# Rework of the right-hand column sums and of the last rows' partial sums and loads in the nested prefix-sum diagonal kernel

A Trainium2 kernel in Tile, reviewed for correctness before it was run.

## The reference

~~~python
import numpy as np
def setup_inputs():
    B, H, W = 4, 4224, 4224
    return {"x": np.random.randn(B, H, W).astype(np.float32)}
def reference(x):
    B, H, W = x.shape
    ps = np.cumsum(np.cumsum(x, axis=1), axis=2)
    N = min(H, W)
    diag = np.diagonal(ps, axis1=1, axis2=2)
    return np.cumsum(diag, axis=1).astype(np.float32)
import numpy as _np_drawn
_drawn = setup_inputs
def setup_inputs():
    _np_drawn.random.seed(240568524)
    return _drawn()
~~~

## The kernel before

This version passed the check below.

~~~python
from contextlib import ExitStack
import concourse.bass as bass
import concourse.tile as tile
from concourse import bass_utils, mybir
from concourse._compat import with_exitstack
FP32 = mybir.dt.float32
BF16 = mybir.dt.bfloat16
I32 = mybir.dt.int32
AX = mybir.AxisListType
ALU = mybir.AluOpType
ACT = mybir.ActivationFunctionType
@with_exitstack
def kernel_body(
    ctx: ExitStack,
    tc: tile.TileContext,
    x: bass.AP,
    out: bass.AP,
):
    nc = tc.nc
    B, H, W = x.shape
    N = H
    P = 128
    F = 3
    F2 = 2 * F
    GW = P * F
    NG = N // GW
    LB = B - 1
    LG = NG - 1
    T0 = LG * GW
    TB = N - P
    NBUF = 3
    NS = NG // 2
    consts = ctx.enter_context(tc.tile_pool(name="consts", bufs=1))
    strips = ctx.enter_context(tc.tile_pool(name="strips", bufs=NBUF))
    mup = ctx.enter_context(tc.tile_pool(name="mup", bufs=1))
    dumpool = ctx.enter_context(tc.tile_pool(name="dump", bufs=1))
    smalls = ctx.enter_context(tc.tile_pool(name="smalls", bufs=2))
    last = ctx.enter_context(tc.tile_pool(name="last", bufs=1))
    psum_d = ctx.enter_context(
        tc.tile_pool(name="psum_d", bufs=2, space=bass.MemoryType.PSUM)
    )
    psum_s = ctx.enter_context(
        tc.tile_pool(name="psum_s", bufs=1, space=bass.MemoryType.PSUM)
    )
    ctx.enter_context(tc.manual_schedule())
    HC = 528
    src_a = x[LB, T0:TB, :].rearrange("(h p) w -> p h w", p=P)
    head = last.tile([P, 2, HC], FP32, name="head")
    nc.sync.dma_start(out=head, in_=src_a[:, :, N - HC : N])
    def strip_tile():
        return strips.tile([P, F2, N], BF16, name="strip")
    def load_rows(o, b, r0):
        f = o.shape[1]
        nc.gpsimd.dma_start(
            out=o, in_=x[b, r0 : r0 + f * P, :].rearrange("(p f) w -> p f w", f=f)
        )
    prefetched = []
    for i in range(NBUF):
        t = strip_tile()
        load_rows(t, 0, i * F2 * P)
        prefetched.append(t)
    sel = consts.tile([P, 2 * NG - 1], BF16, name="sel")
    nc.vector.memset(sel, 0.0)
    nc.vector.memset(sel[:, NG - 1 : NG], 1.0)
    def upper_mask(f):
        um = consts.tile([P, f, f * P], BF16, name=f"um{f}")
        nc.vector.memset(um, 1.0)
        nc.gpsimd.affine_select(
            out=um,
            in_=um,
            compare_op=ALU.is_gt,
            fill=0.0,
            base=0,
            pattern=[[-1, f], [1, f * P]],
            channel_multiplier=-f,
        )
        return um
    sel_f = consts.tile([P, 2 * NG - 1], FP32, name="sel_f")
    nc.vector.tensor_copy(out=sel_f, in_=sel)
    um6 = upper_mask(F2)
    um3 = upper_mask(F)
    um1 = consts.tile([P, GW], BF16, name="um1")
    nc.vector.memset(um1, 1.0)
    nc.gpsimd.affine_select(
        out=um1,
        in_=um1,
        compare_op=ALU.is_gt,
        fill=0.0,
        base=0,
        pattern=[[1, GW]],
        channel_multiplier=-1,
    )
    ident = consts.tile([P, P], FP32, name="ident")
    nc.vector.memset(ident, 1.0)
    nc.gpsimd.affine_select(
        out=ident,
        in_=ident,
        compare_op=ALU.is_equal,
        fill=0.0,
        base=0,
        pattern=[[-1, P]],
        channel_multiplier=1,
    )
    HP = P // 2
    halves = consts.tile([P, HP], FP32, name="halves")
    nc.vector.tensor_add(out=halves, in0=ident[:, :HP], in1=ident[:, HP:])
    ones_row = consts.tile([NG, GW], FP32, name="ones_row")
    nc.vector.memset(ones_row, 1.0)
    def counted(name, rows, width, pieces):
        ti = consts.tile([P, GW], I32, name="counted")[:rows, :width]
        for c0, c1, base, step, cm in pieces:
            nc.gpsimd.iota(
                ti[:, c0:c1],
                pattern=[[step, c1 - c0]],
                base=base,
                channel_multiplier=cm,
            )
        tf = consts.tile([rows, width], FP32, name=name)
        nc.gpsimd.tensor_copy(out=tf, in_=ti)
        return tf
    to_end = counted("to_end", NG, GW, [(0, GW, GW, -1, 0)])
    def between_groups(name, turned):
        t0 = 1 if turned else 0
        earlier = consts.tile([NG, NG], FP32, name="earlier" + name)
        nc.gpsimd.memset(earlier, 1.0)
        pieces = [(t0, NG, -GW * (1 - t0), GW, -GW)]
        if turned:
            pieces.append((0, 1, GW * LG, GW, -GW))
        apart = counted("apart" + name, NG, NG, pieces)
        for t in (earlier, apart):
            nc.gpsimd.affine_select(
                out=t[:, t0:NG],
                in_=t[:, t0:NG],
                compare_op=ALU.is_gt,
                fill=0.0,
                base=t0,
                pattern=[[1, NG - t0]],
                channel_multiplier=-1,
            )
            if turned:
                nc.gpsimd.memset(t[0:1, :], 0.0)
        return earlier, apart
    order_whole = between_groups("_w", False)
    order_last = between_groups("_l", True)
    weights = counted("weights", P, GW, [(0, GW, 1, 1, -1)])
    nc.gpsimd.affine_select(
        out=weights,
        in_=weights,
        compare_op=ALU.is_ge,
        fill=0.0,
        base=0,
        pattern=[[1, GW]],
        channel_multiplier=-1,
    )
    R = P // 4
    steps = consts.tile([P, P], I32, name="steps")
    nc.gpsimd.iota(steps, pattern=[[4, P]], base=7, channel_multiplier=-1)
    nc.vector.tensor_single_scalar(
        out=steps, in_=steps, scalar=2, op=ALU.arith_shift_right
    )
    weights4 = consts.tile([P, P], FP32, name="weights4")
    nc.vector.tensor_scalar_max(out=weights4, in0=steps, scalar1=0.0)
    ident_h = consts.tile([P, P], BF16, name="ident_h")
    nc.vector.tensor_copy(out=ident_h, in_=ident)
    def matmul(o, lhsT, rhs, start=False):
        nc.tensor.matmul(
            o, lhsT=lhsT, rhs=rhs, start=start, stop=False, skip_group_check=True
        )
    def matmul_on(o, lhsT, rhs):
        te = nc.tensor
        te.add_instruction(
            mybir.InstMatmult(
                start_tensor_calc=False,
                stop_tensor_calc=False,
                tile_position=(0, 0),
                tile_size=(P, P if lhsT.shape[-1] > 64 else 32),
                bass_skip_group_check=True,
                ldweights=False,
                name=nc.get_next_instruction_name(),
                engine=te.engine,
                ins=[
                    te.lower_ap(rhs, opt=False),
                    te.lower_ap(lhsT, opt=False, for_matmul_weights=True),
                ],
                outs=[te.lower_ap(o)],
            )
        )
    weights4_h = consts.tile([P, P], BF16, name="weights4_h")
    nc.vector.tensor_copy(out=weights4_h, in_=weights4)
    ones_col = consts.tile([P, 1], FP32, name="ones_col")
    nc.vector.memset(ones_col, 1.0)
    def fold_in(o, src, c0, c1, w, start=False):
        for c in range(c0, c1, w):
            e = min(c + w, c1)
            if c == c0:
                matmul(o[..., : e - c], ident_h, src[..., c:e], start=start)
            else:
                matmul_on(o[..., : e - c], ident_h, src[..., c:e])
    def act_sum(acc, src):
        w = src.shape[-1]
        dump = dumpool.tile([P, 2176], BF16, name="dump")
        nc.scalar.activation(
            out=dump[:, :w], in_=src, func=ACT.Copy, accum_out=acc
        )
    def row_sums(acc, src):
        nc.vector.reduce_sum(out=acc, in_=src, axis=AX.X)
    pairs = []
    def pair_sum(acc, src):
        w = src.shape[-1] // 2
        pair = last.tile([P, 288], FP32, name=f"pair{len(pairs)}")
        pairs.append(pair)
        nc.vector.scalar_tensor_tensor(
            out=pair[:, :w],
            in0=src[:, :w],
            scalar=1.0,
            in1=src[:, w:],
            op0=ALU.mult,
            op1=ALU.add,
            accum_out=acc,
        )
    def masked(o, i, m, acc):
        nc.vector.scalar_tensor_tensor(
            out=o,
            in0=i,
            scalar=1.0,
            in1=m,
            op0=ALU.mult,
            op1=ALU.mult,
            accum_out=acc,
        )
    def scalar_cols(r0):
        return r0 * 9 // 16 // 32 * 32
    rows6, rows3 = [], []
    for i in range(2):
        rows6.append(consts.tile([P, NG + 1, F2], FP32, name=f"rows6_{i}"))
        rows3.append(consts.tile([P, NG, F], FP32, name=f"rows3_{i}"))
        nc.vector.memset(rows6[i], 0.0)
        nc.vector.memset(rows3[i], 0.0)
    asum = last.tile([P, 2, 2], FP32, name="asum")
    dtot = last.tile([P, 1], FP32, name="dtot")
    hs = last.tile([P, 3], FP32, name="hs")
    hu = last.tile([P, 3], FP32, name="hu")
    hmu = last.tile([P, 3, GW], BF16, name="hmu")
    row_sums(hs[:, 0:2], head)
    for h in range(2):
        w = GW - h * P
        masked(hmu[:, h, :w], head[:, h, HC - w : HC], um1[:, :w], hu[:, h : h + 1])
    nc.vector.tensor_sub(out=asum[:, :, 0], in0=hs[:, 0:2], in1=hu[:, 0:2])
    for b in range(B):
        whole = b < LB
        t0 = 0 if whole else 1
        r6, r3 = rows6[b % 2], rows3[b % 2]
        d = psum_d.tile([NG, GW], FP32, name="d")
        first = [True]
        if not whole:
            nc.vector.memset(r6, 0.0)
            nc.vector.memset(r3, 0.0)
        def row_of(j):
            return (j + t0) % NG
        def columns(j, lo, hi, rhs, same=False):
            k = row_of(j)
            lhsT = sel[:, NG - 1 - k : 2 * NG - 1 - k]
            if same:
                matmul_on(d[:, lo:hi], lhsT, rhs)
                return
            matmul(d[:, lo:hi], lhsT, rhs, start=first[0])
            first[0] = False
        def add_up(strip, f, r0, acc, um, wp=0, ws=None, by_rows=False):
            nw = f * P // GW
            g = r0 // GW
            hi = r0 + f * P
            for j in range(g + nw + by_rows, NG):
                for q in range(f):
                    columns(j, 0, GW, strip[:, q, j * GW : (j + 1) * GW], q > 0)
            if ws is None:
                ws = scalar_cols(r0)
            mu = mup.tile([P, f, f * P], BF16, name=f"mu{f}")
            block = strip[:, :, r0:hi]
            nc.vector.tensor_mul(out=mu, in0=block, in1=um)
            nc.vector.tensor_sub(out=block, in0=block, in1=mu)
            if by_rows:
                rowed = mup.tile([P, GW], FP32, name="rowed")
                row_sums(
                    rowed,
                    strip[:, :, hi : hi + GW].rearrange("p q c -> p c q"),
                )
            for h in range(nw):
                for q in range(f):
                    columns(g + h, 0, GW, mu[:, q, h * GW : (h + 1) * GW], q > 0)
            if by_rows:
                k = row_of(g + nw)
                matmul(d, sel_f[:, NG - 1 - k : 2 * NG - 1 - k], rowed)
            for q in range(f):
                if ws > wp:
                    act_sum(acc[:, q, 0:1], strip[:, q, wp:ws])
            row_sums(acc[:, :, 1], strip[:, :, ws:hi])
        acc6 = smalls.tile([P, NS, F2, 2], FP32, name="acc6")
        acc3 = smalls.tile([P, 2, F, 2], FP32, name="acc3")
        nc.vector.memset(acc6[:, 0, :, 0], 0.0)
        def sum_up(acc):
            nc.vector.tensor_add(
                out=acc[..., 1], in0=acc[..., 1], in1=acc[..., 0]
            )
        ns = NS if whole else NS - 1
        for s in range(ns):
            strip = prefetched.pop(0) if prefetched else None
            if strip is None:
                strip = strip_tile()
                load_rows(strip, b, s * F2 * P)
            add_up(
                strip, F2, s * F2 * P, acc6[:, s], um6, by_rows=whole and s > 0
            )
            if not whole and s == 0:
                diag_b = last.tile([P, P], BF16, name="diag_b")
                nc.gpsimd.dma_start(out=diag_b, in_=x[b, TB:N, TB:N])
            if not whole and s == 1:
                row_sums(hs[:, 2:3], diag_b)
                masked(hmu[:, 2, :P], diag_b, um1[:, :P], hu[:, 2:3])
                nc.vector.tensor_sub(out=dtot, in0=hs[:, 2:3], in1=hu[:, 2:3])
                for h in range(3):
                    columns(LG, h * P, GW, hmu[:, h, : GW - h * P], h > 0)
        a6 = acc6[:, :ns]
        sum_up(a6)
        for h in range(2):
            ps = slice(h * HP, (h + 1) * HP)
            k = row_of(h)
            nc.vector.tensor_copy(
                out=r6[ps, k : k + 2 * ns : 2, :], in_=a6[ps, :, :, 1]
            )
        strip = strip_tile()
        if whole:
            load_rows(strip[:, :F], b, T0)
            add_up(strip[:, :F], F, T0, acc3[:, 0], um3)
            sum_up(acc3[:, 0])
            nc.vector.tensor_copy(out=r3[:, LG, :], in_=acc3[:, 0, :, 1])
        else:
            for h in range(2):
                load_rows(strip[:, h * F : h * F + F], b, T0 - (2 - h) * GW)
            add_up(strip[:, :F], F, T0 - 2 * GW, acc3[:, 0], um3)
            sum_up(acc3[:, 0])
            nc.vector.tensor_copy(out=r3[:, row_of(LG - 2), :], in_=acc3[:, 0, :, 1])
            fold_g = psum_s.tile([P, F, 160], FP32, name="fold")
            wp, ws = 1280, 1280 + 1536
            fold_in(fold_g, strip[:, F:], 0, wp, 160, start=True)
            parts = last.tile([P, F, 3], FP32, name="parts")
            add_up(strip[:, F:], F, T0 - GW, parts, um3, wp, ws)
            row_sums(parts[:, :, 2], fold_g)
            row_sums(r3[:, row_of(LG - 1), :], parts)
        if not whole:
            strip = strip_tile()
            part_a = strip[:, 0:2]
            part_b = strip[:, 2, :TB].rearrange("p (s c) -> p s c", s=4)
            acuts = [(1536, N - HC), (0, 1536)]
            for c0, c1 in acuts:
                nc.gpsimd.dma_start(out=part_a[:, :, c0:c1], in_=src_a[:, :, c0:c1])
            CB = TB // 4
            bcut = 768
            for sb, c0, c1 in (
                (0, 0, CB),
                (1, 0, CB),
                (2, 0, CB),
                (3, 0, bcut),
                (3, bcut, CB),
            ):
                r0 = TB + sb * R
                nc.gpsimd.dma_start(
                    out=part_b[:, sb, c0:c1],
                    in_=x[b, r0 : r0 + R, :TB].rearrange("r (k c) -> r k c", k=4)[
                        :, :, c0:c1
                    ],
                )
            fold_a = psum_s.tile([P, 2, 256], FP32, name="fold_a")
            c0, c1 = acuts[0]
            fcuts = [c0, c0 + 768, c0 + 2048, c1]
        def fold_part(i):
            if not whole:
                fold_in(fold_a, part_a, fcuts[i], fcuts[i + 1], 256, start=i == 0)
        for q in range(F2):
            matmul(d[:, q : GW : F2], r6[:, :NG, q], halves)
        fold_part(0)
        for q in range(F):
            matmul(d[:, q : GW : F], r3[:, :, q], ident)
        fold_part(1)
        pu = smalls.tile([NG, 2], FP32, name="pu")
        c12 = smalls.tile([NG, 2, GW], FP32, name="c12")
        row_sums(pu[:, 0:1], d)
        masked(c12[:, 1, :], d, to_end, pu[:, 1:2])
        earlier, apart = order_whole if whole else order_last
        carry_ps = psum_s.tile([NG, 2], FP32, name="carry_ps")
        matmul(carry_ps, earlier, pu, start=True)
        matmul(carry_ps[:, 1:2], apart, pu[:, 0:1])
        fold_part(2)
        carry = smalls.tile([NG, 2], FP32, name="carry")
        nc.vector.tensor_copy(out=carry, in_=carry_ps)
        for i, src in enumerate((d, c12[:, 0, :])):
            nc.vector.tensor_tensor_scan(
                out=c12[:, i, :],
                data0=ones_row,
                data1=src,
                initial=carry[:, i : i + 1],
                op0=ALU.mult,
                op1=ALU.add,
            )
        j1 = NG - t0
        nc.sync.dma_start(
            out=out[b, : j1 * GW].rearrange("(g i) -> g i", i=GW),
            in_=c12[t0:NG, 1, :],
        )
        if whole:
            continue
        M0 = 2 * P
        E0 = GW - R
        fin_a = psum_s.tile([1, M0], FP32, name="fin_a")
        fin_b = psum_s.tile([1, P], FP32, name="fin_b")
        fin_e = psum_s.tile([1, R], FP32, name="fin_e")
        yl = last.tile([1, GW], FP32, name="yl")
        ye = last.tile([1, R], FP32, name="ye")
        def weigh_a(rows, w, start=False):
            matmul(fin_a, rows, w[..., :M0], start=start)
        def weigh_b(rows, w, r0=0, start=False):
            matmul(fin_b[:, r0:], rows, w[..., : P - r0], start=start)
        c0, c1 = acuts[1]
        fold_in(fold_a, part_a, c0, c1, 256)
        by_ps = psum_s.tile([P, P], FP32, name="fold")
        for c in range(0, CB, P):
            matmul(by_ps, part_b[:, 0, c : c + P], weights4_h, start=c == 0)
        by = last.tile([P, P], FP32, name="by")
        nc.scalar.copy(out=by, in_=by_ps)
        weigh_b(dtot, weights, start=True)
        weigh_b(ones_col[0:1], c12[0:1, 1, M0:])
        row_sums(asum[:, :, 1], fold_a)
        arows = last.tile([P, 2], FP32, name="arows")
        nc.vector.tensor_add(out=arows, in0=asum[:, :, 0], in1=asum[:, :, 1])
        weigh_b(ones_col, by)
        weigh_a(arows[:, 0:1], weights, start=True)
        matmul(fin_a[:, P:], arows[:, 1:2], weights[:, :P])
        weigh_b(arows[:, 0:1], weights[:, M0:])
        weigh_b(arows[:, 1:2], weights[:, P:])
        bsum = last.tile([P, 2, 2], FP32, name="bsum")
        esum = last.tile([P, 3], FP32, name="esum")
        act_sum(bsum[:, 0, 0:1], part_b[:, 1, :512])
        pair_sum(bsum[:, 0, 1:2], part_b[:, 1, 512:])
        for i in (1, 0):
            weigh_b(bsum[:, 0, i : i + 1], weights4, R)
        nc.vector.tensor_add(out=yl[:, :M0], in0=fin_a, in1=c12[0:1, 1, :M0])
        nc.sync.dma_start(
            out=out[b, T0 : T0 + M0].unsqueeze(0), in_=yl[:, :M0]
        )
        act_sum(bsum[:, 1, 0:1], part_b[:, 2, :448])
        pair_sum(bsum[:, 1, 1:2], part_b[:, 2, 448:])
        for i in (1, 0):
            weigh_b(bsum[:, 1, i : i + 1], weights4, 2 * R)
        act_sum(esum[:, 0:1], part_b[:, 3, :320])
        pair_sum(esum[:, 1:2], part_b[:, 3, 320:bcut])
        pair_sum(esum[:, 2:3], part_b[:, 3, bcut:])
        nc.scalar.copy(out=yl[:, M0:], in_=fin_b)
        nc.sync.dma_start(
            out=out[b, T0 + M0 : T0 + E0].unsqueeze(0), in_=yl[:, M0:E0]
        )
        for k in (1, 0, 2):
            matmul(fin_e, esum[:, k : k + 1], weights4[:, :R], start=k == 1)
        nc.vector.tensor_add(out=ye, in0=fin_e, in1=yl[:, E0:])
        nc.sync.dma_start(out=out[b, T0 + E0 : N].unsqueeze(0), in_=ye)
_INS = ['x']
_OUTS = [((4, 4224), 'float32')]
def kernel(**inputs):
    import numpy as _np
    import concourse.bacc as _bacc
    import concourse.tile as _tile
    from concourse import mybir as _mybir
    from concourse.bass_utils import run_bass_kernel_spmd as _run
    nc = _bacc.Bacc("TRN2", target_bir_lowering=False, num_devices=1)
    arrays, args = {}, []
    for name in _INS:
        a = _np.ascontiguousarray(inputs[name])
        if a.dtype.kind in "iu":
            a = a.astype(_np.int64)
        arrays[f"in_{name}_dram"] = a
        args.append(nc.dram_tensor(f"in_{name}_dram", a.shape, _mybir.dt.from_np(a.dtype), kind="ExternalInput").ap())
    for i, (shape, dtype) in enumerate(_OUTS):
        dt = _mybir.dt.from_np(_np.dtype(dtype))
        args.append(nc.dram_tensor(f"out_{i}_dram", shape, dt, kind="ExternalOutput").ap())
    with _tile.TileContext(nc) as tc:
        kernel_body(tc, *args)
    r = _run(nc, [arrays], core_ids=[0])
    got = tuple(r.results[0][f"out_{i}_dram"] for i in range(len(_OUTS)))
    return got[0]
~~~

## The change

The change moves the two rightmost column groups of the large strips s=0..3 off TensorE. VectorE adds them into one fp32 buffer per batch, and two fp32 matmuls put that buffer into the accumulator. Half the columns of the last 16 rows are loaded and summed at the start of the kernel, so less data remains to be loaded at the end. The last 32 rows are re-split eight partitions per row with matching weight tables, and the last batch's group store is issued after a more urgent store. The scratch tiles of the pairwise sums are merged into one to make room.

~~~diff
--- before.py
+++ after.py
@@ -29,8 +29,9 @@
     T0 = LG * GW
     TB = N - P
     NBUF = 3
     NS = NG // 2
+    RJ = NG - 2
     consts = ctx.enter_context(tc.tile_pool(name="consts", bufs=1))
     strips = ctx.enter_context(tc.tile_pool(name="strips", bufs=NBUF))
     mup = ctx.enter_context(tc.tile_pool(name="mup", bufs=1))
     dumpool = ctx.enter_context(tc.tile_pool(name="dump", bufs=1))
@@ -46,8 +47,18 @@
     HC = 528
     src_a = x[LB, T0:TB, :].rearrange("(h p) w -> p h w", p=P)
     head = last.tile([P, 2, HC], FP32, name="head")
     nc.sync.dma_start(out=head, in_=src_a[:, :, N - HC : N])
+    RE = 16
+    EK = P // RE
+    EB = N - RE
+    EC = TB // EK // 2
+    src_e = x[LB, EB:N, :TB]
+    early = last.tile([P, EC], FP32, name="early")
+    nc.sync.dma_start(
+        out=early,
+        in_=src_e.rearrange("(a b) (k c) -> a b k c", b=2, k=EK)[:, :, :, :EC],
+    )
     def strip_tile():
         return strips.tile([P, F2, N], BF16, name="strip")
     def load_rows(o, b, r0):
         f = o.shape[1]
@@ -152,15 +163,27 @@
         pattern=[[1, GW]],
         channel_multiplier=-1,
     )
     R = P // 4
-    steps = consts.tile([P, P], I32, name="steps")
-    nc.gpsimd.iota(steps, pattern=[[4, P]], base=7, channel_multiplier=-1)
-    nc.vector.tensor_single_scalar(
-        out=steps, in_=steps, scalar=2, op=ALU.arith_shift_right
-    )
-    weights4 = consts.tile([P, P], FP32, name="weights4")
-    nc.vector.tensor_scalar_max(out=weights4, in0=steps, scalar1=0.0)
+    RL = R - RE
+    def row_weights(name, shift, width, skip=0):
+        k = 1 << shift
+        steps = consts.tile([P, P], I32, name="steps")[:, :width]
+        nc.gpsimd.iota(
+            steps,
+            pattern=[[k, width]],
+            base=2 * k - 1 - k * skip,
+            channel_multiplier=-1,
+        )
+        nc.vector.tensor_single_scalar(
+            out=steps, in_=steps, scalar=shift, op=ALU.arith_shift_right
+        )
+        w = consts.tile([P, width], FP32, name=name)
+        nc.vector.tensor_scalar_max(out=w, in0=steps, scalar1=0.0)
+        return w
+    weights4 = row_weights("weights4", 2, P)
+    weights8 = row_weights("weights8", 3, R)
+    weights_e = row_weights("weights_e", 3, R, RL)
     ident_h = consts.tile([P, P], BF16, name="ident_h")
     nc.vector.tensor_copy(out=ident_h, in_=ident)
     def matmul(o, lhsT, rhs, start=False):
         nc.tensor.matmul(
@@ -206,10 +229,11 @@
         nc.vector.reduce_sum(out=acc, in_=src, axis=AX.X)
     pairs = []
     def pair_sum(acc, src):
         w = src.shape[-1] // 2
-        pair = last.tile([P, 288], FP32, name=f"pair{len(pairs)}")
-        pairs.append(pair)
+        if not pairs:
+            pairs.append(last.tile([P, 288], FP32, name="pair"))
+        pair = pairs[0]
         nc.vector.scalar_tensor_tensor(
             out=pair[:, :w],
             in0=src[:, :w],
             scalar=1.0,
@@ -245,8 +269,10 @@
     for h in range(2):
         w = GW - h * P
         masked(hmu[:, h, :w], head[:, h, HC - w : HC], um1[:, :w], hu[:, h : h + 1])
     nc.vector.tensor_sub(out=asum[:, :, 0], in0=hs[:, 0:2], in1=hu[:, 0:2])
+    earlysum = last.tile([P, 1], FP32, name="earlysum")
+    row_sums(earlysum, early)
     for b in range(B):
         whole = b < LB
         t0 = 0 if whole else 1
         r6, r3 = rows6[b % 2], rows3[b % 2]
@@ -264,37 +290,40 @@
                 matmul_on(d[:, lo:hi], lhsT, rhs)
                 return
             matmul(d[:, lo:hi], lhsT, rhs, start=first[0])
             first[0] = False
-        def add_up(strip, f, r0, acc, um, wp=0, ws=None, by_rows=False):
+        def add_up(strip, f, r0, acc, um, wp=0, ws=None, right=False):
             nw = f * P // GW
             g = r0 // GW
             hi = r0 + f * P
-            for j in range(g + nw + by_rows, NG):
+            for j in range(g + nw, RJ if right else NG):
                 for q in range(f):
                     columns(j, 0, GW, strip[:, q, j * GW : (j + 1) * GW], q > 0)
             if ws is None:
                 ws = scalar_cols(r0)
             mu = mup.tile([P, f, f * P], BF16, name=f"mu{f}")
             block = strip[:, :, r0:hi]
             nc.vector.tensor_mul(out=mu, in0=block, in1=um)
             nc.vector.tensor_sub(out=block, in0=block, in1=mu)
-            if by_rows:
-                rowed = mup.tile([P, GW], FP32, name="rowed")
-                row_sums(
-                    rowed,
-                    strip[:, :, hi : hi + GW].rearrange("p q c -> p c q"),
-                )
             for h in range(nw):
                 for q in range(f):
                     columns(g + h, 0, GW, mu[:, q, h * GW : (h + 1) * GW], q > 0)
-            if by_rows:
-                k = row_of(g + nw)
-                matmul(d, sel_f[:, NG - 1 - k : 2 * NG - 1 - k], rowed)
             for q in range(f):
                 if ws > wp:
                     act_sum(acc[:, q, 0:1], strip[:, q, wp:ws])
             row_sums(acc[:, :, 1], strip[:, :, ws:hi])
+            if right:
+                c0 = max(hi, RJ * GW)
+                to = right_cols[:, c0 - RJ * GW :]
+                for q in range(f):
+                    if r0 == 0 and q == 0:
+                        continue
+                    nc.vector.tensor_add(
+                        out=to,
+                        in0=to if r0 + q > 1 else strip[:, 0, c0:],
+                        in1=strip[:, q, c0:],
+                    )
+        right_cols = mup.tile([P, 2 * GW], FP32, name="right_cols")
         acc6 = smalls.tile([P, NS, F2, 2], FP32, name="acc6")
         acc3 = smalls.tile([P, 2, F, 2], FP32, name="acc3")
         nc.vector.memset(acc6[:, 0, :, 0], 0.0)
         def sum_up(acc):
@@ -306,11 +335,9 @@
             strip = prefetched.pop(0) if prefetched else None
             if strip is None:
                 strip = strip_tile()
                 load_rows(strip, b, s * F2 * P)
-            add_up(
-                strip, F2, s * F2 * P, acc6[:, s], um6, by_rows=whole and s > 0
-            )
+            add_up(strip, F2, s * F2 * P, acc6[:, s], um6, right=True)
             if not whole and s == 0:
                 diag_b = last.tile([P, P], BF16, name="diag_b")
                 nc.gpsimd.dma_start(out=diag_b, in_=x[b, TB:N, TB:N])
             if not whole and s == 1:
@@ -318,8 +345,15 @@
                 masked(hmu[:, 2, :P], diag_b, um1[:, :P], hu[:, 2:3])
                 nc.vector.tensor_sub(out=dtot, in0=hs[:, 2:3], in1=hu[:, 2:3])
                 for h in range(3):
                     columns(LG, h * P, GW, hmu[:, h, : GW - h * P], h > 0)
+        for j in range(RJ, NG):
+            k = row_of(j)
+            matmul(
+                d,
+                sel_f[:, NG - 1 - k : 2 * NG - 1 - k],
+                right_cols[:, (j - RJ) * GW : (j - RJ + 1) * GW],
+            )
         a6 = acc6[:, :ns]
         sum_up(a6)
         for h in range(2):
             ps = slice(h * HP, (h + 1) * HP)
@@ -353,22 +387,20 @@
             acuts = [(1536, N - HC), (0, 1536)]
             for c0, c1 in acuts:
                 nc.gpsimd.dma_start(out=part_a[:, :, c0:c1], in_=src_a[:, :, c0:c1])
             CB = TB // 4
-            bcut = 768
-            for sb, c0, c1 in (
-                (0, 0, CB),
-                (1, 0, CB),
-                (2, 0, CB),
-                (3, 0, bcut),
-                (3, bcut, CB),
-            ):
+            for sb in range(3):
                 r0 = TB + sb * R
                 nc.gpsimd.dma_start(
-                    out=part_b[:, sb, c0:c1],
-                    in_=x[b, r0 : r0 + R, :TB].rearrange("r (k c) -> r k c", k=4)[
-                        :, :, c0:c1
-                    ],
+                    out=part_b[:, sb],
+                    in_=x[b, r0 : r0 + R, :TB].rearrange("r (k c) -> r k c", k=4),
+                )
+            src_l = x[b, EB - RL : EB, :TB]
+            late = part_b[:, 3]
+            for i, (src, c) in enumerate(((src_e, EC), (src_l, 0), (src_l, EC))):
+                nc.gpsimd.dma_start(
+                    out=late[:, i * EC : (i + 1) * EC],
+                    in_=src.rearrange("r (k c) -> r k c", k=EK)[:, :, c : c + EC],
                 )
             fold_a = psum_s.tile([P, 2, 256], FP32, name="fold_a")
             c0, c1 = acuts[0]
             fcuts = [c0, c0 + 768, c0 + 2048, c1]
@@ -400,14 +432,16 @@
                 initial=carry[:, i : i + 1],
                 op0=ALU.mult,
                 op1=ALU.add,
             )
-        j1 = NG - t0
-        nc.sync.dma_start(
-            out=out[b, : j1 * GW].rearrange("(g i) -> g i", i=GW),
-            in_=c12[t0:NG, 1, :],
-        )
+        def store_groups():
+            j1 = NG - t0
+            nc.sync.dma_start(
+                out=out[b, : j1 * GW].rearrange("(g i) -> g i", i=GW),
+                in_=c12[t0:NG, 1, :],
+            )
         if whole:
+            store_groups()
             continue
         M0 = 2 * P
         E0 = GW - R
         fin_a = psum_s.tile([1, M0], FP32, name="fin_a")
@@ -421,13 +455,14 @@
             matmul(fin_b[:, r0:], rows, w[..., : P - r0], start=start)
         c0, c1 = acuts[1]
         fold_in(fold_a, part_a, c0, c1, 256)
         by_ps = psum_s.tile([P, P], FP32, name="fold")
-        for c in range(0, CB, P):
+        for c in range(0, TB // 4, P):
             matmul(by_ps, part_b[:, 0, c : c + P], weights4_h, start=c == 0)
         by = last.tile([P, P], FP32, name="by")
         nc.scalar.copy(out=by, in_=by_ps)
         weigh_b(dtot, weights, start=True)
+        matmul(fin_e, earlysum, weights_e, start=True)
         weigh_b(ones_col[0:1], c12[0:1, 1, M0:])
         row_sums(asum[:, :, 1], fold_a)
         arows = last.tile([P, 2], FP32, name="arows")
         nc.vector.tensor_add(out=arows, in0=asum[:, :, 0], in1=asum[:, :, 1])
@@ -445,21 +480,22 @@
         nc.vector.tensor_add(out=yl[:, :M0], in0=fin_a, in1=c12[0:1, 1, :M0])
         nc.sync.dma_start(
             out=out[b, T0 : T0 + M0].unsqueeze(0), in_=yl[:, :M0]
         )
+        store_groups()
         act_sum(bsum[:, 1, 0:1], part_b[:, 2, :448])
         pair_sum(bsum[:, 1, 1:2], part_b[:, 2, 448:])
         for i in (1, 0):
             weigh_b(bsum[:, 1, i : i + 1], weights4, 2 * R)
-        act_sum(esum[:, 0:1], part_b[:, 3, :320])
-        pair_sum(esum[:, 1:2], part_b[:, 3, 320:bcut])
-        pair_sum(esum[:, 2:3], part_b[:, 3, bcut:])
+        act_sum(esum[:, 0:1], late[:, :EC])
+        for i in (1, 2):
+            pair_sum(esum[:, i : i + 1], late[:, i * EC : (i + 1) * EC])
         nc.scalar.copy(out=yl[:, M0:], in_=fin_b)
         nc.sync.dma_start(
             out=out[b, T0 + M0 : T0 + E0].unsqueeze(0), in_=yl[:, M0:E0]
         )
-        for k in (1, 0, 2):
-            matmul(fin_e, esum[:, k : k + 1], weights4[:, :R], start=k == 1)
+        for i, w in ((0, weights_e), (1, weights8), (2, weights8)):
+            matmul(fin_e, esum[:, i : i + 1], w)
         nc.vector.tensor_add(out=ye, in0=fin_e, in1=yl[:, E0:])
         nc.sync.dma_start(out=out[b, T0 + E0 : N].unsqueeze(0), in_=ye)
 _INS = ['x']
 _OUTS = [((4, 4224), 'float32')]
~~~

## The check

The check is the build for the chip, then a run in the instruction-level simulator with its race detector on. The run must end, and the outputs must be finite and agree with the reference within bounds. The ways it can end:

A. it passes
B. a data race: two accesses to the same memory (SBUF, PSUM or DRAM) that nothing orders, a PSUM bank conflict among them
C. a semaphore race: a wait that different increments can meet, or an increment or clear that is not ordered with a wait and can change what the wait sees
D. deadlock or hang: instructions wait on each other for ever, whether the build finds the cycle, the simulator stops, or the run times out
E. NaN or inf turns up in an output or on the way
F. wrong values: finite, but they differ from the reference by more than the check allows
G. a read of memory that was never written or still holds another tile's data, or an access out of bounds
H. the build refuses the kernel: no space, an operand or instruction that the hardware rules do not allow, or a check of the builder such as low-precision accumulation
I. the chip stops the program with an error

## The review, before the run

Constants: N=4224, GW=384, NG=11, RJ=9, TB=4096, RE=RL=16, EK=8, EB=4208, EC=256, R=32.

**right_cols coverage.** With `range(g + nw, RJ if right else NG)`, TensorE keeps groups up to 8. `c0 = max(hi, RJ * GW)` is 3456 for s=0..3 and 3840 for s=4, so `to` is 768 or 384 wide, equal to `strip[:, q, c0:]`. At s=4 group 9 lies in the diagonal block and is already in `mu`.

In the last batch only s=0..3 use `right=True`. Rows 3072..3839 go through `right=False`, which runs to NG. No row/group pair is lost or counted twice.

**right_cols first write.** r0=0, q=0 is skipped. q=1 gives r0+q=1, so it writes `strip[:, 0] + strip[:, 1]` over all 768 columns. Every later add reads `to` after that, so nothing unwritten is read. The columns lie at or beyond `hi`, so the in-place `tensor_sub` on `block` does not touch them.

**right_cols reuse.** The pool has bufs=1. The next batch's first add waits for the two matmuls reading the old tile, which are earlier in program order, so no cycle forms. `carry_ps` already lives this way.

**PE weight reuse.** `matmul_on` keeps loaded weights. The new fp32 matmuls sit after the strip loop, and the next `columns` call has q=0 and reloads. The fin_e matmul comes after the last `fold_in`. The `start=True` on `d` still comes from `columns`, because s=0 has j=2..8.

**fin_e.** The group now opens with `matmul(fin_e, earlysum, weights_e, start=True)`, and three accumulating matmuls follow. PSUM has two `d` banks plus fold, fold_a, carry_ps, fin_a, fin_b and fin_e, eight in all. As the Trainium skill's PSUM page says, a first matmul clears bits across its bank and quadrants, and no other group shares fin_e's bank.

**Weights.** For p=8r+k, weights8 is (8i+15−p)>>3 = i−r+1. weights_e has base −113, giving i−16−r+1. Negatives are clamped to zero. fin_e position 0 is row 4192; `src_l` starts at 4192 and `src_e` at 4208, so both match. weights4 keeps base 7.

**Row coverage.** `early` has the first 256 of each 512-column segment of `src_e`, `late[:, :EC]` the second, and the other two pieces both halves of `src_l`. esum columns 0, 1, 2 meet weights_e, weights8, weights8. Columns 768..1023 of `late` are not read.

**steps and pair.** The three `steps` tiles share one slot. The second iota on GpSimd waits for VectorE's max, an earlier instruction. `counted` already reuses a slot. The shared `pair` tile is a write-after-write on VectorE that Tile tracks; widths 256, 288, 128 and 128 fit in 288.

**SBUF space.** Net per partition: right_cols against rowed +1536, new weights +256, early and earlysum +1056, three fewer pair tiles −3456. That is 608 bytes less than a version that fitted at about 212,320 of about 212,800.

**Output stores.** The moved `store_groups` covers out[3, :3840]; the others cover 3840..4095, 4096..4191 and 4192..4223. They are disjoint, and c12 is still live.

**Numerics.** right_cols sums at most 30 bf16 values per partition in fp32 and uses an fp32 matmul. `early` stays fp32. The mixed bf16/fp32 `tensor_add` should be legal, since `masked` already mixes dtypes in a vector operation.

**Least trusted place.** The `early` load on nc.sync has a four-dimensional source [8, 2, 8, 256] against a [128, 256] tile. The a and b strides (8448 and 4224) merge into 16, leaving three dimensions. The existing part_b loads already pair [32, 4, c] with [128, c], though on the GpSimd queue. fp32 to fp32 needs no cast, so a hardware queue is allowed. A builder limit on dimensions is the only way seen here for this to be refused.

Chances: A 90%, B 1%, C 0.5%, D 1%, E 0.5%, F 2%, G 1%, H 3.5%, I 0.5%.

Forecast: A

## The result

The version passed the check. It also gave the right result on a Trainium2 chip.

## Why

**Column groups 9 and 10.** The TensorE loop now stops early: `for j in range(g + nw, RJ if right else NG)`, with RJ = 9. VectorE takes the rest from `c0 = max(hi, RJ * GW)`. For s = 0 to 3 that is column 3456, so 768 columns are added. For s = 4 it is 3840, so only group 10 is added, since group 9 is already in `mu` as part of the diagonal block.

Without the `max`, s = 4 would also add group 9 of `strip`. After `nc.vector.tensor_sub(out=block, in0=block, in1=mu)` those columns hold the lower triangle, which the row sums already count. Those values would be counted twice (not run).

The last batch's rows 3072 to 3839 use the default `right=False`, so their loop still reaches NG. Stopping it at RJ for them too would have lost groups 9 and 10 of rows 3072 to 3455, and group 10 of rows 3456 to 3839, whose group 9 is the diagonal block in `mu` (not run).

**First write of `right_cols`.** At r0 = 0 the q = 0 turn is skipped. At q = 1, `in0=to if r0 + q > 1 else strip[:, 0, c0:]` takes the strip, and the full 768 columns are written. With `> 0` this add would have read a buffer not yet written (not run).

**Reuse of `right_cols`.** The pool `mup` has one buffer for each tag. In code order, the two matmuls of `for j in range(RJ, NG)` in one batch come before the first add of the next batch. The add waits for those matmuls, and all that they wait for, the adds included, stands earlier still, so no circle forms.

**Loaded weights on TensorE.** `matmul_on` issues no weight load and relies on the previous one. The new fp32 matmuls stand after the strip loop, and the next `columns` call has q = 0, which loads `sel` again. `matmul(fin_e, earlysum, weights_e, start=True)` stands after the last `fold_in`. Placed between two pieces of a `fold_in`, it would have left the wrong weights in the array (not run).

**Bank of `fin_e`.** Its group now opens earlier and stays open longer. The PSUM pools have two `d` slots and six single tags: fold, fold_a, carry_ps, fin_a, fin_b and fin_e. That is eight banks, so no other group's start clears its bits. The three later matmuls have lost their `start=k == 1`; leaving it would have dropped the `earlysum` part (not run).

**Row weights.** With p = 8r + k, `weights8` is (8i + 15 − p) >> 3 = i − r + 1. `weights_e` has base 15 − 8·16 = −113 and gives i − 16 − r + 1; both are clamped at zero. Position 0 of `fin_e` is row 3840 + 352 = 4192, which is EB − RL, so `src_l` takes `weights8` and `src_e` takes `weights_e`.

The rearranges of `early` and `late` both put row r, segment k on partition 8r + k. `early` holds the first 256 columns of each 512-column segment and `late[:, :EC]` the second.

**SBUF space.** Summing the tiles of the earlier version, padded to 32 bytes per partition, gives 212,320 bytes. The Trainium skill's SBUF page puts the usable space near 208 KiB, or 212,992. The change adds 1536 + 256 + 1056 bytes and frees 3456 by sharing one `pair` tile. With four pair tiles kept, the total would be 215,168, which does not fit (not run).

**Not settled.** No run with a part left out is shown, so each slip above rests on reading alone. How the builder lowers the four-dimensional source of `early` is not shown, only that it was accepted. Neither the error margin nor any gain in speed is shown.

## On a chip

A simulator pass leaves open what state the core starts in: the Trainium skill's PSUM page says that, within one NRT process, data and written-bits persist from the previous kernel. In the code, every accumulation group touched here opens with a start matmul, and the chip run shown gave the right result. Of the runs shown, that one alone bears on whether the weights stay loaded for `matmul_on` on the chip.

## The review in hindsight

The forecast was right. The deciding steps were the trip-by-trip coverage of `right_cols` ("No row/group pair is lost or counted twice"), the first-write trace through `r0 + q > 1`, and the weight formulas with base −113.

Three supports were thinner than they read. For the `steps` slot the review offered "`counted` already reuses a slot", but there both writer and reader are on GpSimd, while `steps` crosses to VectorE. What closes it is the review's own sentence just before, that the second iota waits for VectorE's max, "an earlier instruction".

For the mixed-dtype add it cited `masked`, which is `scalar_tensor_tensor` and not `tensor_add`.

For the moved store it showed that the output ranges are disjoint, but did not trace the sync queue. There `store_groups()` stands behind a store that waits for a `tensor_add`, which needs nothing from either store, so nothing waits in a circle.

The doubt about `early` was rightly left open at a small chance; the build accepted the load.

## What to carry to other kernels

When part of a reduction moves from one engine to another, list every block by row range and column group, and check that each is taken exactly once, the last batch's special path and the diagonal block included. For an accumulator without a memset, find the trip that writes it first and check that it covers the full width. When a PSUM group's start moves, count the banks and, where the group has its bank to itself, check that its first matmul and no later one starts it. When a matmul without a weight load is in use, check what was placed between it and its load.
